# A change to a kernel

A Trainium2 kernel in raw Bass. Each change is traced through the code before it is run; then its result is given, and at the end why.

## The inputs

From the reference program:

~~~python
D_MODEL = 1024
BATCH = 1
SEQ = 512
DEPTH = 1
N_HEADS = 8
N_KV_HEADS = 2
HEAD_DIM = 64
GQA_GROUP = N_HEADS // N_KV_HEADS
ATTN_DIM = N_HEADS * HEAD_DIM
KV_DIM = N_KV_HEADS * HEAD_DIM
WINDOW = 128
ATTN_BLOCK = 128
ROT_DIM = HEAD_DIM // 4
ROPE_THETA = 500000.0
CONV_DIM = D_MODEL // 2
CONV_WIDTH = 3
SPLIT_SIZES = (ATTN_DIM, KV_DIM, KV_DIM, CONV_DIM, CONV_DIM, CONV_DIM, D_MODEL, D_MODEL)
PROJ_WIDTH = sum(SPLIT_SIZES)
SPLIT_POINTS = tuple(int(v) for v in np.cumsum(SPLIT_SIZES)[:-1])
N_GROUPS = 4
EXPERTS_PER_GROUP = 8
N_EXPERTS = N_GROUPS * EXPERTS_PER_GROUP
TOP_K = 2
D_FF_EXPERT = D_MODEL // 4
MOE_BLOCK = 128
NORM_EPS = 1e-6
MASK_VALUE = -1e30
DEPTH_2 = 2
GRID_W = 64
Q_BLOCK = 128
ROPE_THETA_2 = 10000.0
EPS = 1e-6
A_HEADS = 8
A_KV_HEADS = 2
B_HEADS = 8
B_Q_RANK = 384
B_KV_RANK = 256
B_NOPE = 64
B_ROPE = 32
B_V = 64
C_HEADS = 16
C_WIN_ROWS = 8
C_WIN_COLS = 16
D_FF = 4 * D_MODEL
A_Q = A_HEADS * HEAD_DIM
A_KV = A_KV_HEADS * HEAD_DIM
def setup_inputs(seed=0):
    out = dict(first_inputs(seed))
    for name, value in second_inputs(seed + 1).items():
        if name != "x":
            out[name + "_2"] = value
    return out
def setup_inputs(seed=0):
    import zlib
    import numpy as np
    out = dict(_drawn_inputs(seed))
    spreads = {}
    factors = {'q_norm_g': 7.567,
     'k_norm_g': 8.0,
     'attn_sink': 8.0,
     'b_router_group': 7.907,
     'b_router_expert': 5.142,
     'norm_mix_2': 4.155,
     'ev_a_q_norm_2': 8.0,
     'ev_a_k_norm_2': 8.0,
     'ev_b_q_norm_2': 8.0,
     'ev_b_kv_norm_2': 8.0,
     'od_rpb_2': 7.115}
    for name, (base, spread) in spreads.items():
        noise = np.random.default_rng([zlib.crc32(name.encode()), seed]).standard_normal(out[name].shape)
        drawn = base * np.exp(spread * noise) if base else spread * noise
        out[name] = __import__('jax').numpy.asarray(drawn.astype(out[name].dtype))
    for name, factor in factors.items():
        out[name] = (out[name] * factor).astype(out[name].dtype)
    return out
~~~

## The kernel

This version passes the check below. Parts that the changes do not touch are left out, as marked.

~~~python
from contextlib import ExitStack
import numpy as np
import concourse.bass as bass
from concourse import mybir
F = mybir.dt.float32
R = mybir.dt.float32r
I32 = mybir.dt.int32
U32 = mybir.dt.uint32
ALU = mybir.AluOpType
ACT = mybir.ActivationFunctionType
AX = mybir.AxisListType.X
T = 512
D = 1024
# ... lines 14 to 19 left out
SLOTS = NE * CAP
class Queue:
    def __init__(self, eng, sem):
        self.eng, self.sem, self.n, self.seen = eng, sem, 0, {}
    def wait(self, *tokens):
        for t in tokens:
            if t is None:
                continue
            if isinstance(t, list):
                self.wait(*t)
                continue
            sem, value = t
            if self.seen.get(sem.name, 0) < value:
                self.seen[sem.name] = value
                self.eng.wait_ge(sem, value)
    def do(self, fn, *tokens):
        self.wait(*tokens)
        self.n += 1
        fn(self.eng).then_inc(self.sem, 1)
        return (self.sem, self.n)
    def plain(self, fn, *tokens):
        self.wait(*tokens)
        fn(self.eng)
class Count:
    def __init__(self, sem):
        self.sem, self.n = sem, 0
    def load(self, queue, fn, *tokens):
        queue.wait(*tokens)
        self.n += 16
        fn(queue.eng).then_inc(self.sem, 16)
        return (self.sem, self.n)
class Bank:
    def __init__(self, ap):
        self.ap, self.free = ap, []
def program(nc, A, dumps=None):
    ctx = ExitStack()
    with ctx:
        def sem(name):
            return ctx.enter_context(nc.semaphore(name))
        def at(name, shape, dt, kb):
            return nc.alloc_sbuf_tensor_at(name, shape, dt, offset=BASE + int(kb * KB))
        P, V, S, G, Y = (Queue(e, sem(f"q_{n}")) for n, e in (
            ("pe", nc.tensor), ("dve", nc.vector), ("act", nc.scalar), ("pool", nc.gpsimd), ("sp", nc.sync)))
        def count(name):
            return Count(sem(name))
        banks = [Bank(ctx.enter_context(nc.psum_tensor(f"bank{i}", [128, 512], F))) for i in range(8)]
        X = at("X", [128, 8, T], F, 0)
        H = [at(f"H{i}", [128, 2, 8, T], R, 16 + 32 * i) for i in range(2)]
        raw = [at(f"raw{i}", [128, 1024], F, 80 + 4 * i) for i in range(6)]
        whi = [at(f"whi{i}", [128, 1024], R, 104 + 4 * i) for i in range(3)]
        wlo = [at(f"wlo{i}", [128, 1024], R, 116 + 4 * i) for i in range(3)]
        ident = at("ident", [128, 128], F, 128)
        ones = at("ones", [128, 128], F, 128.5)
        bones = at("bones", [128, 128], F, 129)
        permF = at("permF", [128, 128], F, 129.5)
        permA = at("permA", [128, 128], F, 130)
        permB = at("permB", [128, 128], F, 130.5)
# ... lines 77 to 79 left out
        keep = at("keep", [128, 96], F, 132.25)
# ... lines 81 to 84 left out
        rbc = at("rbc", [128, T], F, 136)
# ... lines 86 to 103 left out
        def col(name, i=0, p0=0, p1=128):
            c = VEC[name] + i
            return vec[p0:p1, c:c + 1]
        class Stream:
            def __init__(self, name, chunks, guard, split_guard, ahead=6):
                self.chunks, self.sems = chunks, [count(f"s_{name}{i}") for i in range(6)]
# ... lines 110 to 114 left out
            def load(self):
                c = self.done_load
                if c >= len(self.chunks):
                    return
                ap, kt, m = self.chunks[c]
                self.loaded[c] = self.sems[c % 6].load(
                    Y, lambda e: e.dma_start(raw[c % 6][:, 0:kt * m], ap), self.raw_free[c % 6])
                self.done_load += 1
            def split_to(self, last):
                while self.done_split <= min(last, len(self.chunks) - 1):
                    c = self.done_split
                    _, kt, m = self.chunks[c]
                    r, h, lo = raw[c % 6][:, 0:kt * m], whi[c % 3][:, 0:kt * m], wlo[c % 3][:, 0:kt * m]
                    th = S.do(lambda e, r=r, h=h: e.copy(h, r), self.loaded[c], self.split_free[c % 3])
                    tl = V.do(lambda e, r=r, h=h, lo=lo: e.tensor_tensor(lo, r, h.bitcast(F), ALU.subtract),
                              th, self.loaded[c], self.split_free[c % 3])
                    self.ready[c] = [th, tl]
                    self.raw_free[c % 6] = [th, tl]
                    self.done_split += 1
                    self.load()
            def used(self, c, token):
# ... lines 136 to 141 stand in the diff
                for j, c in enumerate(chunks):
                    if k == 0:
                        P.wait(stream.ready[c], outs[j].free)
                    wh = whi[c % 3][:, k * m:(k + 1) * m]
                    wl = wlo[c % 3][:, k * m:(k + 1) * m]
                    for n, (w, x) in enumerate(((wh, hi), (wh, lo), (wl, hi))):
                        first, last = k == 0 and n == 0, k == len(tiles) - 1 and n == 2
                        fn = lambda e: e.matmul(outs[j].ap[0:m, :], w, x, start=first, stop=last)
                        if last:
                            toks[j] = P.do(fn)
                            stream.used(c, toks[j])
                            stream.split_to(c + 3)
                        else:
# ... lines 155 to 160 stand in the diff
            out = bank.ap[0:m, :]
            P.wait(bank.free)
            total = sum(len(tiles) for _, tiles in parts) * 3
            n = 0
            for c, tiles in parts:
                stream.split_to(c)
                P.wait(stream.ready[c])
                for k, (hi, lo, tok) in enumerate(tiles):
                    P.wait(tok)
                    wh = whi[c % 3][:, k * m:(k + 1) * m]
                    wl = wlo[c % 3][:, k * m:(k + 1) * m]
                    for w, x in ((wh, hi), (wh, lo), (wl, hi)):
                        fn = lambda e, w=w, x=x, n=n: e.matmul(out, w, x, start=(n == 0), stop=(n == total - 1))
                        n += 1
                        if k == len(tiles) - 1 and w is wl:
                            tok = P.do(fn)
                        else:
# ... lines 178 to 183 stand in the diff
            def __init__(self, Hn, gname, acc_free=()):
                self.H, self.g, self.tok = Hn, gname, {}
                self.acc_tok = list(acc_free)
            def tile(self, i, xtok, free, split=True, f32=None):
                if split:
                    hi, lo = self.H[:, 0, i, :], self.H[:, 1, i, :]
# ... lines 190 to 194 left out
                elif f32 is not None:
                    self.tok[i] = [S.do(lambda e: e.activation(f32[:, i, :], X[:, i, :], ACT.Identity, bias=0.0,
                                                               scale=col(self.g, i)), xtok, free)]
# ... lines 198 to 206 left out
            def tiles(self):
                return [(self.H[:, 0, i, :], self.H[:, 1, i, :], self.tok[i]) for i in range(8)]
# ... lines 209 to 216 left out
        def table(name, *tokens):
            S.plain(lambda e: e.preload_act_table_set(name), *tokens)
        def transpose(out, in_, idn):
            return lambda e: e.transpose(out, in_, idn)
        def attention(pairs, PT, Pb, scale, pt_free, p_free, names):
# ... lines 222 to 271 left out
            def norm(u):
                pi, hd, b = units[u]
                lo, hi = pairs[pi]["kbs"][b]
                nk = (hi - lo) * 128
                pb, s = Pb[u % len(Pb)], st[u % 4]
                t = state[u]
                if pairs[pi]["sink"] is not None:
                    t = [V.do(lambda e: e.tensor_tensor(s[:, 2:3], s[:, 2:3], s[:, 3:4], ALU.add), t)]
                tr = V.do(lambda e: e.reciprocal(s[:, 4:5], s[:, 2:3]), t)
                tg = G.do(lambda e: e.tensor_scalar(pb[:, 0:nk], pb[:, 0:nk], s[:, 4:5], 1.0, ALU.mult, ALU.mult),
                          tr, state[u])
                sfree[u % 4] = [tg]
                state[u] = [tg]
            def turn(u):
# ... lines 286 to 289 left out
                P.wait(state[u], bank.free)
# ... lines 291 to 305 left out
            def values(pi):
                pr = pairs[pi]
                bank = banks[OB[pi % len(OB)]]
                P.wait(bank.free, pt_ready[pi], pr["v_ready"])
# ... lines 310 to 345 left out
        stream = Stream("a", W1, [], [], 1)
# ... lines 347 to 350 left out
        for sb_, name in consts:
# ... lines 352 to 354 left out
            c_ready = c_const.load(Y, lambda e, a=sb_, b=src: e.dma_start(a[:], b))
# ... lines 356 to 358 left out
        def nxt():
            cur[0] += 1
            return cur[0] - 1
        c_t = count("s_tabs")
        ropeF = at("ropeF", [128, 2, T], F, 156)
        maskF = at("maskF", [128, 384], F, 160)
        zero = at("zero", [128, 1024], F, 200)
        t_tab = c_t.load(Y, lambda e: e.dma_start(ropeF[:, :, :], A["c_ropeF"].rearrange("p (a t) -> p a t", a=2)))
        t_tab = c_t.load(Y, lambda e: e.dma_start(maskF[:, :], A["c_maskF"]))
        c_zero = count("s_zero")
# ... lines 369 to 438 stand in the diff
                        f = transpose(b2.ap[:, b * 128:(b + 1) * 128], z[:, b * 128:(b + 1) * 128], ident[:, :])
                        if b < 3:
                            P.plain(f)
                        else:
                            t2 = P.do(f)
# ... lines 444 to 450 stand in the diff
        for i in range(2):
            t_pad.append(V.do(lambda e, i=i: e.memset(upad[i][:, 0:1], 0.0)))
            t_pad.append(V.do(lambda e, i=i: e.memset(upad[i][:, T + 1:T + 2], 0.0)))
        H1 = H[1][:, :, :, :].rearrange("p a k t -> p (a k) t")
        attn_hi, attn_lo = (lambda i: H1[:, i, :]), (lambda i: H1[:, 4 + i, :])
# ... lines 456 to 467 stand in the diff
            a1 = V.do(lambda e: e.tensor_tensor(ta[:, :], bc[0].ap[:, :], rbc[:, :], ALU.mult), bc[1], n1.r, f)
            bc[0].free = [a1]
            a2 = V.do(lambda e: e.tensor_tensor(tb[:, :], bx[0].ap[:, :], rbc[:, :], ALU.mult), bx[1], f)
            bx[0].free = [a2]
            a3 = V.do(lambda e: e.tensor_tensor(u[:, 1:T + 1], ta[:, :], tb[:, :], ALU.mult), a1, a2, t_pad, f)
            a4 = S.do(lambda e: e.activation(tc[:, :], u[:, 1:T + 1], ACT.Identity, bias=col("cvb", i),
                                             scale=col("cv1", i)), a3, f)
# ... lines 475 to 480 left out
            a8 = V.do(lambda e: e.tensor_tensor(ta[:, :], tc[:, :], tb[:, :], ALU.mult), a6, a7)
            a9 = S.do(lambda e: e.copy(conv_hi(i), ta[:, :]), a8)
            a10 = V.do(lambda e: e.tensor_tensor(conv_lo(i), ta[:, :], conv_hi(i).bitcast(F), ALU.subtract), a9)
            cfree[i % 2] = [a10]
            conv_tok[i] = [a9, a10]
# ... lines 486 to 491 stand in the diff
            def out(bank, to):
                src = view(bank.ap) if view else bank.ap[:, :]
                a = S.do(lambda e: e.copy(hi, src), to)
                b = V.do(lambda e: e.tensor_tensor(lo, src, hi.bitcast(F), ALU.subtract), a, to)
# ... lines 496 to 515 left out
        before = [(V.sem, V.n), (S.sem, S.n), (G.sem, G.n), (P.sem, P.n)]
# ... lines 517 to 521 left out
        for i in range(8):
# ... lines 523 to 530 left out
            t2 = S.do(lambda e: e.activation(a[:, :], a[:, :], ACT.Sigmoid), t1)
            t3 = V.do(lambda e: e.tensor_tensor(b[:, :], a[:, :], ap[0].ap[:, :], ALU.mult), t2, ap[1], f)
            ap[0].free = [t3]
            t4 = V.do(lambda e: e.tensor_tensor(c[:, :], gc[0].ap[:, :], rbc[:, :], ALU.mult), gc[1], f)
# ... lines 535 to 573 left out
        def logits(k):
            P.wait(lg.free, n2.tok[k], c_ready)
# ... lines 576 to 599 left out
        P.wait(sc.free, n2.acc_tok)
# ... lines 601 to 607 left out
        t1 = S.do(lambda e: e.activation(rc, sc.ap[:, 0:4], ACT.Ln, bias=col("eps"), scale=1.0 / D), ts)
        sc.free = [t1]
# ... lines 610 to 613 left out
        t1 = V.do(lambda e: e.tensor_copy(lgs[:, :], lg.ap[0:36, :]), t_lg, gates_done)
        lg.free = [t1]
        lb = banks[6]
        P.wait(t1, lb.free)
# ... lines 618 to 626 left out
        for b in range(4):
            for hf in range(2):
                bank = banks[n % 4]
                P.wait(bank.free, n2.tok[7])
# ... lines 631 to 651 left out
        for b in range(4):
            last = V.do(lambda e: e.scalar_tensor_tensor(L[:, b, :], lb.ap[:, b * 36:(b + 1) * 36], rc[:, b:b + 1],
                                                         bro[:, :], ALU.mult, ALU.add), t_lt, t_rc, c_ready)
        lb.free = [last]
# ... lines 656 to 672 left out
        t1 = v(lambda e: e.tensor_tensor(gd[:, :, :], GL, gmx[:, :, :].to_broadcast([128, 4, 4]), ALU.subtract))
        t2 = S.do(lambda e: e.activation(gd[:, :, :], gd[:, :, :], ACT.Exp), t1)
# ... lines 675 to 685 left out
        t1 = v(lambda e: e.tensor_tensor(dd[:, :, :], m2[:, :, :], m1[:, :, :], ALU.subtract))
        t2 = S.do(lambda e: e.activation(ex[:, :, :], dd[:, :, :], ACT.Exp), t1)
# ... lines 688 to 699 left out
        P.wait(t_as, rk.free)
# ... lines 701 to 710 left out
        t1 = v(lambda e: e.tensor_copy(RK[:, :, :], rk.ap[:, 0:128].rearrange("p (t n) -> p t n", n=32)), t_rk)
        rk.free = [t1]
# ... lines 713 to 741 left out
        t1 = v(lambda e: e.tensor_reduce(fl[:, :], flag[:, :], AX, ALU.add))
        t2 = P.do(lambda e: e.matmul(rk.ap[0:1, 0:1], fl[:, 0:1], ones[:, 0:1], start=True, stop=True), t1, rk.free)
        t_flag = v(lambda e: e.tensor_copy(fli[:, :], rk.ap[0:1, 0:1]), t2)
        rk.free = [t_flag]
# ... lines 746 to 753 left out
        for q in (P, V, S, G, Y):
            q.wait(t_flag)
# ... lines 756 to 770 left out
        def turn_rows(p):
            t = hb_at[p]
            toks = []
            for hf in range(2):
                bank = banks[hf]
                P.wait(bank.free, t)
# ... lines 777 to 783 left out
                dst = hT[:, 4 * hf:4 * hf + 4, :]
                src = bank.ap[:, :].rearrange("p (k q) -> p k q", q=128)
                if hf:
                    t2 = V.do(lambda e: e.tensor_copy(dst, src), t1, hT_free)
                else:
                    t2 = S.do(lambda e: e.copy(dst, src), t1, hT_free)
# ... lines 790 to 795 left out
        for j in range(2):
            load_dn(2, j, t_sc)
        W2 = []
        for i in range(6):
# ... lines 800 to 810 stand in the diff
            for q in range(4):
                for i in range(8):
                    W2.append((A[f"w_up{l}"][8 * q + i], 8, 128))
                for i in range(8):
                    W2.append((A[f"w_down{l}"][8 * q + i], 8, 128))
# ... lines 816 to 822 left out
        for p in range(NP):
            s = p % 3
            bank = banks[2 + p % 2]
            P.wait(bank.free, hT_tok[p], gu_at[p])
# ... lines 827 to 836 left out
            t2 = S.do(lambda e: e.activation(hid[:, :], bank.ap[:, 0:256], ACT.Silu), t1, hid_free[0])
            t3 = V.do(lambda e: e.tensor_tensor(hid[:, :], hid[:, :], bank.ap[:, 256:512], ALU.mult), t2, t1)
# ... lines 839 to 844 left out
            P.wait(t3, tb.free)
            P.plain(transpose(tb.ap[:, 0:128], hid[:, 0:128], ident[:, :]))
            t4 = P.do(transpose(tb.ap[:, 128:256], hid[:, 128:256], ident[:, :]))
            hid_free[0] = [t4]
            t5 = V.do(lambda e: e.tensor_copy(hidT[:, :, :], tb.ap[:, 0:256].rearrange("p (k q) -> p k q", q=128)),
# ... lines 850 to 852 left out
            for h2 in range(2):
                ob = banks[5 + h2]
                P.wait(t5, dn_at[p], ob.free)
# ... lines 856 to 883 left out
        YG = [[at(f"YG{k}{b}", [128, D], F, 144 + 16 * k + 4 * b) for b in range(4)] for k in range(2)]
        c_yg = [count(f"s_yg{b}") for b in range(4)]
        cur[0] = 0
        c_t2 = count("s_tabs2")
# ... lines 888 to 895 left out
        n3 = Norm(H[0], "gm0", n2.acc_read)
# ... lines 897 to 905 left out
        for b in range(4):
# ... lines 907 to 909 left out
            for hf in range(2):
                bank = banks[bn % 8]
                bn += 1
                P.wait(bank.free, t2)
# ... lines 914 to 925 left out
        at_branch = [(V.sem, V.n), (S.sem, S.n), (G.sem, G.n), (P.sem, P.n)]
# ... lines 927 to 941 left out
        def rest_all():
# ... lines 943 to 947 left out
            for x in range(NE):
# ... lines 949 to 955 left out
                oP.wait(wt[x])
                hid_tok = []
                for m in range(2):
                    t = []
                    for j in range(2):
                        oP.wait(free[1 + 2 * m + j])
# ... lines 962 to 971 left out
                    t2 = oV.do(lambda e: e.tensor_tensor(b[:, :], ups[2 * m + 1][:, :], rbc[:, :], ALU.mult), t[1])
                    free[1 + 2 * m], free[2 + 2 * m] = t1, t2
                    t3 = oS.do(lambda e: e.activation(a[:, :], a[:, :], ACT.Silu), t1)
                    t4 = oV.do(lambda e: e.tensor_tensor(b[:, :], b[:, :], gate[:, :], ALU.mult), t2, tg)
                    free[0] = t4
                    hid_tok.append(oV.do(lambda e: e.tensor_tensor(a[:, :], a[:, :], b[:, :], ALU.mult), t3, t4))
                for i in range(8):
                    n = 5 + i % 3
                    oP.wait(free[n], hid_tok)
# ... lines 981 to 987 left out
                    x_tok = oV.do(lambda e: e.tensor_tensor(X[:, i, :], X[:, i, :], outs[n - 5][:, :], ALU.add),
# ... lines 989 to 992 left out
        with nc.If(left_over > 0):
            for q in (oP, oV, oS, oY):
                q.wait(at_branch)
            rest_all()
            for q in (oP, oV, oS, oY):
                q.wait((oP.sem, oP.n), (oV.sem, oV.n), (oS.sem, oS.n))
        table("natural_log_exp_and_others")
        before = [(V.sem, V.n), (S.sem, S.n), (G.sem, G.n), (P.sem, P.n)]
        for i in range(8):
# ... lines 1002 to 1018 stand in the diff
        facc = [at(f"facc{i}", [128, T], F, 174 + 2 * i) for i in range(2)]
        fq = [at(f"fq{i}", [128, T], F, 178 + 2 * i) for i in range(2)]
        fr = {0: list(before), 1: list(before)}
        rX = [n3.r, t_tabA]
        ZA = (wz, ws, wn)
        qk2 = {}
        def v_natural(i, z, t1, dst, names, p0=0, p1=128):
            b2 = banks[names]
            P.wait(t1, b2.free)
            w = p1 - p0
            for b in range(4):
                f = transpose(b2.ap[:, b * w:(b + 1) * w], z[p0:p1, b * 128:(b + 1) * 128], ident[p0:p1, p0:p1])
                if b < 3:
                    P.plain(f)
                else:
                    t2 = P.do(f)
            t3 = V.do(lambda e: e.tensor_copy(dst, b2.ap[:, 0:4 * w].rearrange("p (a b) -> p a b", b=w)), t2)
# ... lines 1036 to 1061 stand in the diff
            q = tm[i % 2]
            dst = facc[a] if i in (0, 3) else q
            ts = S.do(lambda e: e.activation(dst[:, :], bank.ap[:, :], ACT.Square), tok, before,
                      [] if i in (0, 3) else sq_free[i % 2])
            tl = V.do(lambda e: e.scalar_tensor_tensor(CH[:, 1, i, :], bank.ap[:, :], col("bg", i),
                                                       CH[:, 0, i, :].bitcast(F), ALU.mult, ALU.subtract),
                      th, ts, tok, before)
            c_tok[i] = [th, tl]
            if i in (0, 3):
                fac_tok[a] = [ts]
            else:
                fac_tok[a] = [V.do(lambda e: e.tensor_tensor(facc[a][:, :], facc[a][:, :], q[:, :], ALU.add),
# ... lines 1074 to 1081 stand in the diff
        t_r2 = V.do(lambda e: e.tensor_tensor(r2[:, :], rbc[:, :], rbc[:, :], ALU.mult), n3.r, fr[0], fr[1])
        for a, w in ((0, 384), (1, 256)):
            bk = banks[4 + a]
            t1 = P.do(lambda e: e.matmul(bk.ap[:, :], ones[:, :], facc[a][:, :], start=True, stop=True),
                      fac_tok[a], bk.free)
            t2 = V.do(lambda e: e.tensor_tensor(facc[a][:, :], bk.ap[:, :], r2[:, :], ALU.mult), t1, t_r2)
            bk.free = [t2]
            t3 = S.do(lambda e: e.activation(facc[a][:, :], facc[a][:, :], ACT.Ln, bias=col("eps"), scale=1.0 / w),
# ... lines 1090 to 1095 stand in the diff
        fQ = [at(f"fQ{i}", [128, T], F, 178 + 2 * i) for i in range(2)]
        before = [(V.sem, V.n), (S.sem, S.n), (G.sem, G.n), (P.sem, P.n)]
        FULL = [(0, 4)] * 4
        H1v = H[1]
        mix_tok = {}
        prs = []
        for i in range(4):
            def out(bank, to, i=i):
                mix_tok[i] = split_out(H1v[:, 0, i, :], H1v[:, 1, i, :])(bank, to)
                return mix_tok[i]
            prs.append(dict(
                q=lambda hd, b, i=i: qA[64 * hd:64 * hd + 64, i, b * 128:(b + 1) * 128],
                k=lambda hd, lo, hi: kA[64 * hd:64 * hd + 64, lo * 128:hi * 128],
                kbs=FULL, ready=lambda hd, b, i=i: [qk2[i], qk2["k"]], mask=None, sink=None,
# ... lines 1110 to 1158 stand in the diff
        before = [(V.sem, V.n), (S.sem, S.n), (G.sem, G.n), (P.sem, P.n)]
        prs = []
        for i in range(4):
            def out(bank, to, i=i):
# ... lines 1163 to 1173 stand in the diff
            nn = Norm(Hn, gname, prev.acc_read)
            for i in range(8):
                bank, tok = gemm(stream2, [(nxt(), tiles)], G8)
                xt = V.do(lambda e: e.tensor_tensor(X[:, i, :], X[:, i, :], bank.ap[:, :], ALU.add), tok, (V.sem, V.n))
                bank.free = [xt]
                nn.tile(i, [xt], h_free, split=Hn is not None)
            nn.finish(banks[7], [(V.sem, V.n), prev.r])
            return nn
        U = at("U", [128, 2, 8, T], R, 144)
        fu = [at(f"fu{i}", [128, T], F, 176 + 2 * i) for i in range(4)]
        def ffn(nn, Hn, gname, h_free):
            before = [(V.sem, V.n), (S.sem, S.n), (G.sem, G.n), (P.sem, P.n)]
# ... lines 1186 to 1188 left out
            for q in range(4):
                u_tok = {}
                for i in range(8):
# ... lines 1192 to 1196 left out
                    t2 = S.do(lambda e: e.activation(b[:, :], a[:, :], ACT.Square), t1, ffree[i % 2])
                    t3 = S.do(lambda e: e.copy(U[:, 0, i, :], b[:, :]), t2, down)
                    t4 = V.do(lambda e: e.tensor_tensor(U[:, 1, i, :], b[:, :], U[:, 0, i, :].bitcast(F),
# ... lines 1200 to 1211 left out
            out.finish(banks[7], [(V.sem, V.n)])
            return out
        before = [(V.sem, V.n), (S.sem, S.n), (G.sem, G.n), (P.sem, P.n)]
# ... lines 1215 to 1217 left out
        before = [(V.sem, V.n), (S.sem, S.n), (G.sem, G.n), (P.sem, P.n)]
# ... lines 1219 to 1243 left out
                def w(i=i, bank=bank, tok=tok):
                    z = cz[i % 2]
                    t1 = V.do(lambda e: e.tensor_tensor(blocked(z[:, :]), by_row(bank.ap[:, :]), by_row(rbc[:, :]),
                                                        ALU.mult), tok, n5.r, zf[i % 2])
                    bank.free = [t1]
                    vc[i % 8], tf = v_natural(i, z, t1, vC[:, :, 128 * (i % 8):128 * (i % 8) + 128], 4 + i % 2)
                    zf[i % 2] = [tf]
                later(w)
        flush()
        before = [(V.sem, V.n), (S.sem, S.n), (G.sem, G.n), (P.sem, P.n)]
# ... lines 1254 to 1265 left out
        def used(pi, hd, b, t):
            if b == 3:
                h = 2 * pi + hd
                bia_free[h % 2] = [t]
                if h + 2 < 16:
                    load_bias(h + 2)
# ... lines 1272 to 1287 left out
        before = [(V.sem, V.n), (S.sem, S.n), (G.sem, G.n), (P.sem, P.n)]
# ... lines 1289 to 1296 left out
        Y.wait(t_out, y_tok, t_sc, zeroed)
# ... lines 1298 to 1300 left out
def tables():
# ... lines 1302 to 1312 left out
    def perm(pairs, size=128):
        m = np.zeros((128, 128), f)
        for a, b_ in pairs:
# ... lines 1316 to 1319 left out
    def table(size, parts):
        cs = np.zeros((size, 2, T), f)
        cs[:, 0] = 1
        for a, b_, ang in parts:
            for i in (a, b_):
                cs[i, 0], cs[i, 1] = np.cos(ang), np.sin(ang)
        return cs.reshape(size, 2 * T)
# ... lines 1327 to 1331 left out
    def axial(base, d):
        inv = (f(10000.0) ** (-np.arange(0, d, 2, dtype=f) / f(d))).astype(f)
        out = []
        for part, pos in ((0, row), (1, colm)):
            for i in range(d // 2):
                a = base + part * d + i
                out.append((a, a + d // 2, (pos * inv[i]).astype(f)))
        return out
# ... lines 1340 to 1348 stand in the diff
def layout(v):
    f = np.float32
    a = {}
    def arr(n):
        return np.asarray(v[n])
    def tiles(w, m=128):
        k, n = w.shape
        return np.ascontiguousarray(w.reshape(k // 128, 128, n // m, m).transpose(2, 1, 0, 3)).reshape(
            n // m, 128, (k // 128) * m)
# ... lines 1358 to 1372 left out
    a["b_router"] = np.broadcast_to(br, (128, 36)).copy()
    gu = np.concatenate([arr("w_gate_e")[0], arr("w_up_e")[0]], 2)
    a["w_gu"] = np.ascontiguousarray(gu.reshape(NE, 8, 128, 512).transpose(0, 2, 1, 3)).reshape(NE, 128, 4096)
    a["w_dn"] = np.ascontiguousarray(arr("w_down_e")[0].reshape(NE, 2, 128, D).transpose(0, 2, 1, 3)).reshape(
        NE, 128, 2048)
# ... lines 1378 to 1386 stand in the diff
        a[f"w_up{l}"] = tiles(arr("ffn_w_up_2")[l])
        d = arr("ffn_w_down_2")[l].reshape(4, 8, 128, 8, 128).transpose(0, 3, 2, 1, 4)
        a[f"w_down{l}"] = np.ascontiguousarray(d).reshape(32, 128, 1024)
    a["w2_qkv"] = tiles(arr("od_w_qkv_2")[0])
    a["w2_odo"] = tiles(arr("od_w_out_2")[0])
# ... lines 1392 to 1395 left out
    for base, nb, first, lo in ((0, 2, 0, 0), (256, 3, 1, 0), (640, 2, 3, 2)):
# ... lines 1397 to 1428 left out
def kernel(**inputs):
# ... lines 1430 to 1433 left out
    A = {}
    for name, a in arrays.items():
        A[name] = nc.dram_tensor("in_" + name, a.shape, mybir.dt.from_np(a.dtype), kind="ExternalInput").ap()
    A["hbuf"] = nc.dram_tensor("hbuf", (SLOTS, D), F, kind="Internal").ap()
    A["ybuf"] = nc.dram_tensor("ybuf", (SLOTS, D), F, kind="Internal").ap()
    A["outT"] = nc.dram_tensor("outT", (128, 8 * T), F, kind="ExternalOutput").ap()
# ... lines 1440 to 1443 left out
~~~

## The check

Each version is built for the chip and then run in the instruction-level simulator with its race detector on. The run must end, and the outputs must be finite and agree with the reference within bounds. A version can fail by a data race, a semaphore race, a deadlock, NaN or inf, wrong values, a read of memory that it has not written, or a refusal by the build. The simulator fills memory that was never written with NaN and refuses most reads of bytes that still belong to an earlier tile.

## Change 1, to the kernel above

~~~diff
--- before.py
+++ after.py
@@ -136,6 +136,7 @@
                 self.split_free[c % 3] = [token]
         def gemm_group(stream, chunks, tiles, pool, m=128):
             outs = [banks[b] for b in pool[:len(chunks)]]
+            bank_turn[0] = len(chunks)
             toks = [None] * len(chunks)
             for k, (hi, lo, tok) in enumerate(tiles):
                 P.wait(tok)
@@ -155,6 +156,21 @@
                             P.plain(fn)
             return list(zip(outs, toks))
         bank_turn = [0]
+        pend = []
+        def later(fn, n=1):
+            pend.append([n, fn])
+        def tick():
+            due = []
+            for p in pend:
+                p[0] -= 1
+                if p[0] <= 0:
+                    due.append(p)
+            for p in due:
+                pend.remove(p)
+                p[1]()
+        def flush():
+            while pend:
+                tick()
         def gemm(stream, parts, pool, m=128):
             bank = banks[pool[bank_turn[0] % len(pool)]]
             bank_turn[0] += 1
@@ -178,6 +194,7 @@
                             P.plain(fn)
                 stream.used(c, tok)
                 stream.split_to(c + 2)
+            tick()
             return bank, tok
         sq_free = [[], []]
         class Norm:
@@ -369,70 +386,65 @@
         t_z = G.do(lambda e: e.memset(zero[:, :], 0.0))
         def zero_rows(i):
             return c_zero.load(Y, lambda e: e.dma_start(A["hbuf"][i * 128:(i + 1) * 128, :], zero[:, :]), t_z)
+        G8 = [0, 1, 2, 3]
         table("natural_log_exp_and_others")
         n1 = Norm(H[0], "g1")
         for i in range(8):
             n1.tile(i, x_load[i], [])
             if i in (0, 3, 6):
                 stream.split_to(i // 3)
-        first = gemm_group(stream, [nxt() for _ in range(3)], n1.tiles(), [0, 1, 2])
+        first = gemm_group(stream, [nxt() for _ in range(3)], n1.tiles(), G8)
         n1.finish(banks[7], [])
-        G8 = [0, 1, 2, 3]
         qF = at("qF", [128, 4, T], F, 144)
         kF = at("kF", [128, T], F, 152)
         vF = at("vF", [128, 4, 128], F, 154)
         qz = [at(f"qz{i}", [128, T], F, 188 + 2 * i) for i in range(2)]
         qs = [at(f"qs{i}", [128, T], F, 192 + 2 * i) for i in range(2)]
         qn = [at(f"qn{i}", [128, T], F, 196 + 2 * i) for i in range(2)]
-        def head_norm_rope(i, bank, tok, r, g, perm, rope, dst, fr, extra, Z=None):
+        def head_norm_rope(i, bank, tok, r, g, perm, rope, dst, fr, extra, Z, done):
             z, s, m = Z[0][i % 2], Z[1][i % 2], Z[2][i % 2]
             f = fr.setdefault(i % 2, [])
             t1 = V.do(lambda e: e.tensor_tensor(z[:, :], bank.ap[:, :], r[:, :], ALU.mult), tok, extra, f)
             bank.free = [t1]
             t2 = S.do(lambda e: e.activation(s[:, :], z[:, :], ACT.Square), t1, f)
-            b2 = banks[4 + i % 2]
-            t3 = P.do(lambda e: e.matmul(b2.ap[:, :], bones[:, :], s[:, :], start=True, stop=True), t2, b2.free)
-            t4 = S.do(lambda e: e.activation(s[:, :], b2.ap[:, :], ACT.Ln, bias=col("eps"), scale=1.0 / 64), t3)
-            b2.free = [t4]
-            t5 = S.do(lambda e: e.activation(s[:, :], s[:, :], ACT.Exp, scale=-0.5), t4)
-            t6 = V.do(lambda e: e.scalar_tensor_tensor(m[:, :], z[:, :], g, s[:, :], ALU.mult, ALU.mult), t5, t1, f)
-            return rope_only(i, m, t6, perm, rope, dst, fr, extra, z, s, 128)
-        def rope_only(i, m, t6, perm, rope, dst, fr, extra, z, s, M):
+            def norm():
+                b2 = banks[4 + i % 2]
+                t3 = P.do(lambda e: e.matmul(b2.ap[:, :], bones[:, :], s[:, :], start=True, stop=True), t2, b2.free,
+                          c_ready)
+                t4 = S.do(lambda e: e.activation(s[:, :], b2.ap[:, :], ACT.Ln, bias=col("eps"), scale=1.0 / 64), t3)
+                b2.free = [t4]
+                t5 = S.do(lambda e: e.activation(s[:, :], s[:, :], ACT.Exp, scale=-0.5), t4)
+                t6 = V.do(lambda e: e.scalar_tensor_tensor(m[:, :], z[:, :], g, s[:, :], ALU.mult, ALU.mult),
+                          t5, t1, f)
+                later(lambda: turned(t6))
+            def turned(t6):
+                done(rope_only(i, m, t6, perm, rope, dst, fr, extra, z, s))
+            later(norm)
+        def rope_only(i, m, t6, perm, rope, dst, fr, extra, z, s):
             b3 = banks[6 + i % 2]
-            t7 = P.do(lambda e: e.matmul(b3.ap[0:M, :], perm[0:M, 0:M], m[0:M, :], start=True, stop=True),
-                      t6, b3.free)
-            t8 = G.do(lambda e: e.tensor_tensor(z[0:M, :], m[0:M, :], rope[0:M, 0, :], ALU.mult), t6, extra)
-            t9 = V.do(lambda e: e.tensor_tensor(s[0:M, :], b3.ap[0:M, :], rope[0:M, 1, :], ALU.mult), t7, t6, extra)
+            t7 = P.do(lambda e: e.matmul(b3.ap[:, :], perm[:, :], m[:, :], start=True, stop=True), t6, b3.free)
+            t8 = G.do(lambda e: e.tensor_tensor(z[:, :], m[:, :], rope[:, 0, :], ALU.mult), t6, extra)
+            t9 = V.do(lambda e: e.tensor_tensor(s[:, :], b3.ap[:, :], rope[:, 1, :], ALU.mult), t7, t6, extra)
             b3.free = [t9]
-            t10 = V.do(lambda e: e.tensor_tensor(dst, z[0:M, :], s[0:M, :], ALU.add), t8, t9, extra)
+            t10 = V.do(lambda e: e.tensor_tensor(dst, z[:, :], s[:, :], ALU.add), t8, t9, extra)
             fr[i % 2] = [t10, t7]
             return [t10]
         fr = {}
         qk_ready = {}
-        pend = []
         rX = [n1.r, t_tab]
-        def later(fn):
-            pend.append(fn)
-            while len(pend) > 1:
-                pend.pop(0)()
-        def flush():
-            while pend:
-                pend.pop(0)()
         ZF = (qz, qs, qn)
         for i in range(6):
-            bank, tok = first[i] if i < 3 else gemm(stream, [(nxt(), n1.tiles())], G8)
-            if i < 4:
-                def w(i=i, bank=bank, tok=tok):
-                    qk_ready[i] = head_norm_rope(i, bank, tok, rbc, col("qg"), permF, ropeF, qF[:, i, :], fr, rX, ZF)
-            elif i == 4:
-                def w(i=i, bank=bank, tok=tok):
-                    qk_ready["k"] = head_norm_rope(i, bank, tok, rbc, col("kg"), permF, ropeF, kF[:, :], fr, rX, ZF)
+            bank, tok = first[i]
+            if i < 5:
+                dst, g = (qF[:, i, :], "qg") if i < 4 else (kF[:, :], "kg")
+                head_norm_rope(i, bank, tok, rbc, col(g), permF, ropeF, dst, fr, rX, ZF,
+                               lambda t, i=i: qk_ready.update({i if i < 4 else "k": t}))
             else:
-                def w(i=i, bank=bank, tok=tok):
-                    z = qz[i % 2]
-                    t1 = V.do(lambda e: e.tensor_tensor(z[:, :], bank.ap[:, :], rbc[:, :], ALU.mult), tok, rX,
-                              fr.get(i % 2))
-                    bank.free = [t1]
+                z = qz[i % 2]
+                t1 = V.do(lambda e: e.tensor_tensor(z[:, :], bank.ap[:, :], rbc[:, :], ALU.mult), tok, rX,
+                          fr.get(i % 2))
+                bank.free = [t1]
+                def w(i=i, z=z, t1=t1):
                     b2 = banks[4 + i % 2]
                     P.wait(t1, b2.free)
                     for b in range(4):
@@ -444,7 +456,9 @@
                     t3 = V.do(lambda e: e.tensor_copy(vF[:, :, :], b2.ap[:, :].rearrange("p (a b) -> p a b", b=128)), t2)
                     b2.free = [t3]
                     qk_ready["v"] = [t3]
-            later(w)
+                later(w)
+            if i < 5:
+                first.append(gemm(stream, [(nxt(), n1.tiles())], G8))
         upad = [at(f"upad{i}", [128, T + 2], F, 183 + 2.25 * i) for i in range(2)]
         cf = [at(f"cf{i}", [128, T], F, 162 + 2 * i) for i in range(6)]
         t_pad = []
@@ -456,12 +470,10 @@
         conv_hi, conv_lo = (lambda i: H1[:, 8 + i, :]), (lambda i: H1[:, 12 + i, :])
         conv_tok, cfree = {}, [[], []]
         for i in range(4):
-            bc = gemm(stream, [(nxt(), n1.tiles())], G8)
-            if i == 0:
-                flush()
+            bc = first[6] if i == 0 else gemm(stream, [(nxt(), n1.tiles())], G8)
             for j in range(4):
                 zeroed = zero_rows(4 * i + j)
-            bx = gemm(stream, [(nxt(), n1.tiles())], G8)
+            bx = first[7] if i == 0 else gemm(stream, [(nxt(), n1.tiles())], G8)
             bb = gemm(stream, [(nxt(), n1.tiles())], G8)
             u, (ta, tb, tc) = upad[i % 2], cf[3 * (i % 2):3 * (i % 2) + 3]
             f = cfree[i % 2]
@@ -486,6 +498,7 @@
         PTF = [[at("PTF0", [128, 4, T], F, 162), at("PTF1", [128, 4, T], F, 170)],
                [at("PTF2", [128, 4, T], F, 178), at("PTF3", [128, 4, T], F, 194)]]
         PbF = [at(f"PbF{i}", [128, 384], F, 188 + 1.5 * i) for i in range(4)]
+        flush()
         before = [(V.sem, V.n), (S.sem, S.n), (G.sem, G.n), (P.sem, P.n), zeroed]
         attn_tok = {}
         def split_out(hi, lo, view=None):
@@ -800,11 +813,12 @@
             W2.append((A["w2_in"][i], 8, 128))
         for i in range(5):
             W2.append((A["w2_c"][i], 8, 128))
-        W2.append((A["w2_kr"][0], 8, 96))
+        W2.append((A["w2_kr"][0], 8, 128))
         for i in range(8):
-            W2.append((A["w2_uq"][i], 3, 96))
-        for i in range(8):
-            W2.append((A["w2_ukv"][i], 2, 128))
+            W2.append((A["w2_uq"][i], 3, 128))
+        for i in range(4):
+            W2.append((A["w2_uk"][i], 2, 128))
+        W2.append((A["w2_uv"], 2, 512))
         for i in range(8):
             W2.append((A["w2_evo"][i], 8, 128))
         def ffn_chunks(l):
@@ -1002,17 +1016,17 @@
             n3.tile(i, xmoe, moe_done + before)
             if i < 3:
                 stream2.split_to(i)
-        first = gemm_group(stream2, [nxt() for _ in range(3)], n3.tiles(), [0, 1, 2])
+        first = gemm_group(stream2, [nxt() for _ in range(3)], n3.tiles(), G8)
         n3.finish(banks[7], n2r)
         ropeA = at("ropeA", [128, 2, T], F, 156)
-        ropeB = at("ropeB", [96, 2, T], F, 152)
+        ropeB = at("ropeB", [128, 2, T], F, 152)
         t_tabA = c_t2.load(Y, lambda e: e.dma_start(ropeA[:, :, :], A["c_ropeA"].rearrange("p (a t) -> p a t", a=2)),
                            before)
         qA = at("qA", [128, 4, T], F, 144)
         kA = at("kA", [128, T], F, 152)
         vA = at("vA", [128, 4, 128], F, 154)
         CH = at("CH", [128, 2, 5, T], R, 182)
-        KR = at("KR", [96, T], F, 202)
+        KR = at("KR", [128, T], F, 202)
         wz = [at(f"wz{i}", [128, T], F, 162 + 2 * i) for i in range(2)]
         ws = [at(f"ws{i}", [128, T], F, 166 + 2 * i) for i in range(2)]
         wn = [at(f"wn{i}", [128, T], F, 170 + 2 * i) for i in range(2)]
@@ -1036,26 +1050,25 @@
             b2.free = [t3]
             return [t3], t2
         for i in range(6):
-            bank, tok = first[i] if i < 3 else gemm(stream2, [(nxt(), n3.tiles())], G8)
+            bank, tok = first[i]
             if i < 5:
-                def w(i=i, bank=bank, tok=tok):
-                    dst, g = (qA[:, i, :], "aqg") if i < 4 else (kA[:, :], "akg")
-                    qk2[i if i < 4 else "k"] = head_norm_rope(i, bank, tok, rbc, col(g), permA, ropeA, dst, fr,
-                                                              rX, ZA)
+                dst, g = (qA[:, i, :], "aqg") if i < 4 else (kA[:, :], "akg")
+                head_norm_rope(i, bank, tok, rbc, col(g), permA, ropeA, dst, fr, rX, ZA,
+                               lambda t, i=i: qk2.update({i if i < 4 else "k": t}))
             else:
-                def w(i=i, bank=bank, tok=tok):
-                    z = wz[i % 2]
-                    t1 = V.do(lambda e: e.tensor_tensor(z[:, :], bank.ap[:, :], rbc[:, :], ALU.mult), tok, rX,
-                              fr.get(i % 2))
-                    bank.free = [t1]
-                    qk2["v"], fr[i % 2] = v_natural(i, z, t1, vA[:, :, :], 4 + i % 2)
-                    fr[i % 2] = [fr[i % 2]]
-            later(w)
+                z = wz[i % 2]
+                t1 = V.do(lambda e: e.tensor_tensor(z[:, :], bank.ap[:, :], rbc[:, :], ALU.mult), tok, rX,
+                          fr.get(i % 2))
+                bank.free = [t1]
+                def w(i=i, z=z, t1=t1):
+                    qk2["v"], t = v_natural(i, z, t1, vA[:, :, :], 4 + i % 2)
+                    fr[i % 2] = [t]
+                later(w)
+            if i < 5:
+                first.append(gemm(stream2, [(nxt(), n3.tiles())], G8))
         c_tok, fac_tok = {}, [[], []]
         for i in range(5):
-            bank, tok = gemm(stream2, [(nxt(), n3.tiles())], G8)
-            if i == 0:
-                flush()
+            bank, tok = first[6 + i] if i < 2 else gemm(stream2, [(nxt(), n3.tiles())], G8)
             a = 0 if i < 3 else 1
             th = S.do(lambda e: e.activation(CH[:, 0, i, :], bank.ap[:, :], ACT.Identity, bias=0.0,
                                              scale=col("bg", i)), tok, before)
@@ -1074,8 +1087,9 @@
                                    ts, fac_tok[a])]
                 sq_free[i % 2] = list(fac_tok[a])
             bank.free = [th, tl, ts]
-        bank, tok = gemm(stream2, [(nxt(), n3.tiles())], G8, m=96)
-        t_krz = V.do(lambda e: e.tensor_tensor(KR[:, :], bank.ap[0:96, :], rbc[0:96, :], ALU.mult), tok, n3.r, before)
+        bank, tok = gemm(stream2, [(nxt(), n3.tiles())], G8)
+        flush()
+        t_krz = V.do(lambda e: e.tensor_tensor(KR[:, :], bank.ap[:, :], rbc[:, :], ALU.mult), tok, n3.r, before)
         bank.free = [t_krz]
         r2 = wn[0]
         f_ready = []
@@ -1090,6 +1104,17 @@
                       t2)
             t4 = S.do(lambda e: e.activation(facc[a][:, :], facc[a][:, :], ACT.Exp, scale=-0.5), t3)
             f_ready.append(V.do(lambda e: e.tensor_tensor(fq[a][:, :], facc[a][:, :], rbc[:, :], ALU.mult), t4, n3.r))
+        fcol = keep[:, 16:20]
+        P.wait(f_ready[1], banks[6].free)
+        for b in range(4):
+            fn = lambda e, b=b: e.matmul(banks[6].ap[:, b:b + 1], fq[1][0:1, b * 128:(b + 1) * 128], ones[0:1, 0:1],
+                                         start=True, stop=True)
+            if b < 3:
+                P.plain(fn)
+            else:
+                t1 = P.do(fn)
+        t_fcol = V.do(lambda e: e.tensor_copy(fcol, banks[6].ap[:, 0:4]), t1)
+        banks[6].free = [t_fcol]
         PTA = [[at("PTA0", [128, 4, T], F, 162), at("PTA1", [128, 4, T], F, 170)],
                [at("PTA2", [128, 4, T], F, 24), at("PTA3", [128, 4, T], F, 32)]]
         PbA = [at(f"PbA{i}", [128, T], F, 16 + 2 * i) for i in range(4)]
@@ -1110,49 +1135,62 @@
                 v=lambda kb, hd: vA[:, kb, 64 * hd:64 * hd + 64], v_ready=qk2["v"], out=out))
         attention(prs, PTA, PbA, 0.125, before, before, ([0, 1, 2, 7], [3, 4], [5, 6]))
         before = [(V.sem, V.n), (S.sem, S.n), (G.sem, G.n), (P.sem, P.n)]
-        qB = at("qB", [96, 8, T], F, 16)
-        kB = at("kB", [96, 8, T], F, 32)
+        qB = at("qB", [128, 8, T], F, 16)
+        kB = at("kB", [128, 8, T], F, 32)
         vB = at("vB", [128, 4, T], F, 144)
-        bz = [at(f"bz{i}", [128, T], F, 162 + 2 * i) for i in range(2)]
-        bs = [at(f"bs{i}", [128, T], F, 166 + 2 * i) for i in range(2)]
+        turnQ = [at(f"turnQ{i}", [128, T], F, 156 + 2 * i) for i in range(2)]
+        bz = at("bz", [128, T], F, 162)
+        bs = at("bs", [128, T], F, 166)
         t_tabB = c_t2.load(Y, lambda e: e.dma_start(ropeB[:, :, :], A["c_ropeB"].rearrange("p (a t) -> p a t", a=2)),
                            before)
-        fr = {0: list(before), 1: list(before)}
-        rX = [t_tabB, f_ready]
-        krt = [KR, None]
+        for i in range(2):
+            t_tabQ = c_t2.load(Y, lambda e: e.dma_start(turnQ[i][:, :], A["c_turnQ"][i]), before)
         cq = [(CH[:, 0, k, :], CH[:, 1, k, :], c_tok[k]) for k in range(3)]
         ckv = [(CH[:, 0, k, :], CH[:, 1, k, :], c_tok[k]) for k in range(3, 5)]
-        t_kr = rope_only(1, KR, t_krz, permB, ropeB, bs[0][0:96, :], fr, [rX, before], bz[1], bs[1], 96)
-        t_kc = G.do(lambda e: e.tensor_copy(kB[64:96, :, :], bs[0][64:96, :].unsqueeze(1).to_broadcast([32, 8, T])),
-                    t_kr, before)
-        fr[0] = [t_kc]
+        t_kr = rope_only(1, KR, t_krz, permB, ropeB, bs[:, :], {}, [t_tabB, before], bz, bs)
+        t_kc = []
+        for odd in range(2):
+            p0 = 0 if odd else 64
+            t_kc.append(G.do(lambda e: e.tensor_copy(
+                kB[p0:p0 + 64, :, :].rearrange("p (h o) t -> p h o t", o=2)[:, :, odd, :],
+                bs[p0:p0 + 64, :].unsqueeze(1).to_broadcast([64, 4, T])), t_kr, before))
+        t_fq = [V.do(lambda e, i=i: e.tensor_tensor(turnQ[i][:, :], turnQ[i][:, :], fq[0][:, :], ALU.mult),
+                     t_tabQ, f_ready) for i in range(2)]
         bq, bk2, bv = {}, {}, {}
         for i in range(8):
-            bank, tok = gemm(stream2, [(nxt(), cq)], G8, m=96)
-            def w(i=i, bank=bank, tok=tok):
-                dst = qB[:, i, :]
-                t1 = V.do(lambda e: e.tensor_tensor(dst, bank.ap[0:96, :], fq[0][0:96, :], ALU.mult), tok, rX, before)
-                bank.free = [t1]
-                bq[i] = rope_only(i, dst, t1, permB, ropeB, dst, fr, [rX, fr[i % 2]], bz[i % 2], bs[i % 2], 96)
-            later(w)
-        vt_free = [[], []]
-        for i in range(8):
+            bank, tok = gemm(stream2, [(nxt(), cq)], G8)
+            bq[i] = [V.do(lambda e: e.tensor_tensor(qB[:, i, :], bank.ap[:, :], turnQ[i % 2][:, :], ALU.mult), tok,
+                          t_fq, before)]
+            bank.free = bq[i]
+        for i in range(4):
             bank, tok = gemm(stream2, [(nxt(), ckv)], G8)
-            if i == 0:
-                flush()
-                vz = [at(f"vz{j}", [128, T], F, 170 + 2 * j) for j in range(2)]
-            def w(i=i, bank=bank, tok=tok):
-                z = vz[i % 2]
-                t1 = V.do(lambda e: e.tensor_tensor(kB[0:64, i, :], bank.ap[0:64, :], fq[1][0:64, :], ALU.mult), tok,
-                          rX, before)
-                t2 = V.do(lambda e: e.tensor_tensor(z[64:128, :], bank.ap[64:128, :], fq[1][64:128, :], ALU.mult),
-                          tok, before, vt_free[i % 2])
-                bank.free = [t1, t2]
-                bk2[i] = [t1, t_kc]
-                bv[i], tf = v_natural(i, z, t2, vB[:, :, 64 * i:64 * i + 64], 4 + i % 2, 64, 128)
-                vt_free[i % 2] = [tf]
-            later(w)
-        flush()
+            for odd in range(2):
+                p0 = 64 * odd
+                t1 = V.do(lambda e: e.tensor_tensor(kB[p0:p0 + 64, 2 * i + odd, :], bank.ap[p0:p0 + 64, :],
+                                                    fq[1][p0:p0 + 64, :], ALU.mult), tok, f_ready, before)
+                bk2[2 * i + odd] = [t1, t_kc]
+            bank.free = [t1]
+        c = nxt()
+        stream2.split_to(c)
+        for b in range(4):
+            bank = banks[4 + b]
+            P.wait(bank.free, stream2.ready[c], c_tok[3], c_tok[4])
+            n = 0
+            for k in range(2):
+                hi, lo = (CH[:, a, 3 + k, b * 128:(b + 1) * 128] for a in range(2))
+                wh, wl = (w[c % 3][:, k * 512:(k + 1) * 512] for w in (whi, wlo))
+                for x, w in ((hi, wh), (lo, wh), (hi, wl)):
+                    fn = lambda e, n=n: e.matmul(bank.ap[:, :], x, w, start=(n == 0), stop=(n == 5))
+                    n += 1
+                    if n == 6:
+                        tok = P.do(fn)
+                    else:
+                        P.plain(fn)
+            bv[b] = [S.do(lambda e: e.activation(vB[:, b, :], bank.ap[:, :], ACT.Copy, bias=0.0,
+                                                 scale=fcol[:, b:b + 1]), tok, t_fcol, before)]
+            bank.free = bv[b]
+        stream2.used(c, tok)
+        stream2.split_to(c + 2)
         PTB = [[at("PTB0", [128, 4, T], F, 162), at("PTB1", [128, 4, T], F, 170)],
                [at("PTB2", [128, 4, T], F, 190), at("PTB3", [128, 4, T], F, 198)]]
         PbB = [at(f"PbB{i}", [128, T], F, 182 + 2 * i) for i in range(4)]
@@ -1163,11 +1201,11 @@
                 mix_tok[4 + i] = split_out(H1v[:, 0, 4 + i, :], H1v[:, 1, 4 + i, :])(bank, to)
                 return mix_tok[4 + i]
             prs.append(dict(
-                q=lambda hd, b, i=i: qB[0:96, 2 * i + hd, b * 128:(b + 1) * 128],
-                k=lambda hd, lo, hi, i=i: kB[0:96, 2 * i + hd, lo * 128:hi * 128],
+                q=lambda hd, b, i=i: qB[:, 2 * i + hd, b * 128:(b + 1) * 128],
+                k=lambda hd, lo, hi, i=i: kB[:, 2 * i + hd, lo * 128:hi * 128],
                 kbs=FULL, ready=lambda hd, b, i=i: [bq[2 * i + hd], bk2[2 * i + hd]], mask=None, sink=None,
                 v=lambda kb, hd, i=i: vB[:, kb, 64 * (2 * i + hd):64 * (2 * i + hd) + 64],
-                v_ready=[bv[2 * i], bv[2 * i + 1]], out=out))
+                v_ready=[bv[b] for b in range(4)], out=out))
         attention(prs, PTB, PbB, float(np.float32(96.0) ** np.float32(-0.5)), before, before,
                   ([0, 1, 2, 7], [3, 4], [5, 6]))
         def project(tiles, Hn, gname, prev, h_free):
@@ -1340,9 +1378,15 @@
     pa = axial(0, 32) + axial(64, 32)
     c["c_permA"] = perm([x[:2] for x in pa])
     c["c_ropeA"] = table(128, pa)
-    pb = axial(64, 16)
+    pb = [x for p in range(4) for x in axial(32 * p, 16)]
     c["c_permB"] = perm([x[:2] for x in pb])
-    c["c_ropeB"] = table(96, pb)
+    c["c_ropeB"] = table(128, pb)
+    turn = np.ones((2, 128, T), f)
+    for i, p in enumerate((64, 0)):
+        for a, b_, ang in axial(0, 16):
+            turn[i, p + a], turn[i, p + b_] = np.cos(ang), np.cos(ang)
+            turn[i, p + 32 + a], turn[i, p + 32 + b_] = -np.sin(ang), np.sin(ang)
+    c["c_turnQ"] = turn
     i, j = np.arange(128)[:, None], np.arange(384)[None, :] - 128
     c["c_maskF"] = np.where(np.abs(i - j) <= 128, 0, NEG).astype(f)
     return c
@@ -1378,9 +1422,17 @@
     w = arr("ev_w_in_2")[0]
     a["w2_in"] = tiles(np.concatenate([w[:, 0:512][:, pair], w[:, 512:768]], 1))
     a["w2_c"] = tiles(w[:, 768:1408])
-    a["w2_kr"] = tiles(np.concatenate([np.zeros((D, 64), f), w[:, 1408:1440]], 1), 96)
-    a["w2_uq"] = tiles(arr("ev_b_w_uq_2")[0], 96)
-    a["w2_ukv"] = tiles(arr("ev_b_w_ukv_2")[0])
+    a["w2_kr"] = tiles(np.concatenate([w[:, 1408:1440]] * 4, 1))
+    partner = np.arange(32) ^ 8
+    uq = []
+    for i in range(8):
+        h = arr("ev_b_w_uq_2")[0][:, 96 * i:96 * i + 96]
+        nope, rope = h[:, :64], h[:, 64:]
+        uq += [rope, rope[:, partner], nope] if i % 2 else [nope, rope, rope[:, partner]]
+    a["w2_uq"] = tiles(np.concatenate(uq, 1))
+    ukv = arr("ev_b_w_ukv_2")[0].reshape(256, 8, 128)
+    a["w2_uk"] = tiles(np.ascontiguousarray(ukv[:, :, :64]).reshape(256, 512))
+    a["w2_uv"] = np.ascontiguousarray(ukv[:, :, 64:]).reshape(2, 128, 512).transpose(1, 0, 2).reshape(128, 1024).copy()
     rows = np.concatenate([pair, np.arange(512, 1024)])
     a["w2_evo"] = tiles(arr("ev_w_out_2")[0][rows])
     for l in range(2):
~~~

### Trace

1. Hunks in order.
- `gemm_group` sets `bank_turn[0]`. `later`/`tick`/`flush` are rewritten, and `gemm` ends in `tick()`.
- `head_norm_rope` is split into an immediate part, `norm` and `turned`. The first two projection loops run gemms ahead through `first.append`.
- `flush` moves to just before the attention F `before`.
- W2 chunks become `w2_kr` at 128, `w2_uq` at 3x128, four `w2_uk` and one `w2_uv` of 2x512.
- `ropeB` and `KR` grow to 128 partitions. `fcol` uses `keep[:, 16:20]` and bank 6.
- The B block gets `qB`/`kB` of 128 partitions, `turnQ` at 156 and 158 KB loaded on `c_t2`, single `bz`/`bs`, and v computed directly in banks 4 to 7. Host tables follow.

2. Can a gemm take a bank not yet given a release? The group uses banks 0, 1, 2 and sets the turn to 3.
- i=0: the head sets `banks[0].free`, and the gemm takes bank 3.
- i=1: bank 1 is freed and bank 0 is taken. i=2 takes bank 1. i=3 frees bank 3 (`first[3]`) and takes bank 2. i=4 frees bank 0 and takes bank 3.
- i=5 frees bank 1. `first` then holds 8 entries, 6 and 7 in banks 2 and 3.
- Conv i=0 runs `bb` in bank 0, freed at i=4. `bank.free = [t1]`, now outside the deferred part, closes this.

3. Do the deferred parts see the right scratch guards? The tick at i=0 runs norm0. At i=1 it runs turned0, then norm1.
- The head at i=2 therefore reads `fr[0]` already holding `[t10, t7]` of i=0, and t10 carries t8.
- i=5 reads `fr[1]`, set by turned3 in the tick of i=4. turned4 and the v turn run in the tick of the next gemm.
- A callback appended during a tick lies outside `due`, so it is not run early. `lambda t, i=i` and `w(i=i, z=z, t1=t1)` bind their values.

4. Is the new matmul on `bones` ordered behind its load? t3 now waits `c_ready`, and t4, t5 and t6 chain from it. The tick of the conv i=0 `bb` gemm, which comes before `before = [... P.n), zeroed]`, puts the v transposes ahead of any reuse of 188 KB.

5. Second projection loop: the same bank run gives `first[6]` and `first[7]` to c trips 0 and 1. Trip 2 takes bank 0, trip 3 bank 1, trip 4 bank 2, and the kr gemm bank 3. Each previous user has set `free` by then. `r2 = wn[0]` is written under `fr[0], fr[1]`, final after the `flush()` that follows the kr gemm.

6. Chunk count: 6+5+1+8+4+1+8 entries against `nxt()` calls of 6, 5, 1, 8, 4, 1, then 8 in the projection. Widths are 1024, 384, 256 and 1024 columns, all within `raw`. `w2_uv` is laid out [128, 2*512], matching `k * 512:(k + 1) * 512`.

7. Rotation algebra: an even head's q rows are nope 0..63, rope 64..95, partner 96..127. kB holds nope at 0..63 and the rotated key twice at 64..127.
- `np.arange(32) ^ 8` pairs a with a+8, as `axial(0, 16)` does. Row p+a gets cos and row p+32+a gets -sin, so the products sum to the rotated dot product.
- Odd heads swap the halves in both `turn[1]` and `p0`. The sign inside `perm` is left out, so this rests on the usual convention.

8. `fcol`: stationary `fq[1][0:1, 128]` against `ones[0:1, 0:1]` gives [128, 1] per block in bank 6. Each start clears status bits, not data, so four columns survive (the Trainium skill's PSUM page). Other users of `keep` are left out.

9. v path: lhsT is CH [128,128] and the moving operand is 512 wide, so one bank per block. The scale is `fcol` per token partition, with `t_fcol` waited. Banks 4 to 7 wait their `free`. `rope_only` with `dst` and `s` both `bs` is an exact in-place add on one engine.

10. Space reuse: `turnQ` at 156..160 covers `ropeA`, and `ropeB` at 152..156 covers `kA` and `vA`. All three loads wait `before`, taken after attention A. `bz` and `bs` lie over PTA0, whose users `before` also covers.

11. Are the loads of the B block told apart by their semaphore? Queue Y issues
`t_tabB = c_t2.load(Y, ... ropeB ...)`, then twice
`t_tabQ = c_t2.load(Y, ... turnQ[i] ...)`.
- Let `c_t2` stand at N once ropeA has landed. The tokens are then N+16 for ropeB, N+32 for turnQ0 and N+48 for turnQ1.
- Between the three, Y waits only on `before`, already seen after the first. All three transfers are therefore in flight on one semaphore.

12. Does anything wait at the middle value? `rope_only(1, KR, t_krz, permB, ropeB, ..., [t_tabB, before], ...)` passes `t_tabB` as `extra`.
- t8 on gpsimd and t9 on vector each wait `c_t2 >= N+16`, then read `ropeB`.
- Each transfer adds its 16 piece by piece as its engines finish. Increments from turnQ0 or turnQ1 can fill the count while part of ropeB is outstanding. The Trainium skill's DMA page gives this case: with two DMAs in flight on one semaphore, the earlier threshold can pass before the earlier data has landed. Issue order on Y does not order completion.

13. Could another wait close it? `t_krz` covers only KR, and t7 on P reads `permB`. `t_tabQ` at N+48 would cover everything, but only `t_fq` waits it, and that is emitted on V after t9 and t10. Before the change the B block made one `c_t2` load, under `before`. The printed groups on `c_t`, `c_const` and `c_zero` also share a counter, but keep only the last token. Nothing printed closes this one.

14. Ranking. Bank rotation, deferred turns and shapes close on printed lines, and so does the algebra but for the sign inside `perm`. The unclosed fault is the wait at N+16, which increments of three unordered transfers can meet. It exists on every schedule as a semaphore ambiguity; a stale read of `ropeB` is only its possible consequence. The forecast is that the race detector reports a semaphore race on `c_t2` in the B block.

Verdict before the run: it fails with a semaphore race (chance of passing: 15 in 100).

### Result

The version failed with a semaphore race.

~~~text
SemaphoreRace: Pool (I-10007) waits for semaphore $143 s_tabs2 >= 32, which can be met by SP (I-10000) (incremented it to 32) and also by SP (I-10002) (incremented it to 64): on hardware the wait may pass after either.
~~~

## Trying a fix

Step 12 found this: Pool's wait on `s_tabs2` >= 32 is t8 waiting for `t_tabB`, and the increment to 64 is the second `turnQ` load. The repair must wait for the full count; `t_tabQ` supplies it without another semaphore.

~~~diff
--- before.py
+++ after.py
@@ -1148,5 +1148,5 @@
         cq = [(CH[:, 0, k, :], CH[:, 1, k, :], c_tok[k]) for k in range(3)]
         ckv = [(CH[:, 0, k, :], CH[:, 1, k, :], c_tok[k]) for k in range(3, 5)]
-        t_kr = rope_only(1, KR, t_krz, permB, ropeB, bs[:, :], {}, [t_tabB, before], bz, bs)
+        t_kr = rope_only(1, KR, t_krz, permB, ropeB, bs[:, :], {}, [t_tabQ, before], bz, bs)
         t_kc = []
         for odd in range(2):
~~~

Pool and Vector now wait for 64, which needs every increment of `ropeB` and both `turnQ` loads, so no partial count can pass. Those loads precede `rope_only` on Y and wait only on `before`, so no cycle arises. The remaining risk is a fault hidden behind the first, chiefly `fcol` in `keep`, whose other users are left out, or the new rotation algebra. Chance of passing: 83 in 100.

The patched version passed the check.

The run confirms the cause and that no second fault failed the check; the patched version was not run on a chip. The patch removes the race, but t8 and t9 now also wait for both `turnQ` loads, which they do not read, so that overlap is given up. "The repair must wait for the full count" is too strong: a counter of its own for the `turnQ` loads would also separate them.

## Why change 1 failed

By the Trainium skill's DMA page, each engine of a DMA adds to the semaphore as its share lands, so with several loads in flight on one semaphore only a count that takes in all of them shows that a given one has landed. Before the change `ropeB` was the B block's only load on `c_t2`, so its value could not be filled by another.

A chip would be exposed too: t8 and t9 could read part of `ropeB` before it lands. That stale read was not run.

The trace in hindsight. Steps 11 and 12 decided it, and they hold. The message settles the open N of step 11 as 16. It names the Pool wait but not the Vector wait of t9, which takes the same token through `extra`; the patched line changes both. Step 7 left the sign inside `perm` to "the usual convention", and step 8 left the other users of `keep` to lines not printed; both pieces stand unchanged in the patched version, whose pass settles them for the check only.

To carry over. When a change adds a DMA on a counter that already has a load in flight, check whether any reader waits for the earlier load's value rather than the last; if one does, and nothing orders the new load after that wait or after the earlier load has landed, the new increments can meet the wait.
